# A change to a kernel

A Trainium2 kernel in Tile. Each change is traced through the code before it is run; then its result is given, and at the end why.

## The inputs

From the reference program:

~~~python
D_MODEL = 1024
BATCH = 1
SEQ = 1024
DEPTH = 1
N_META = 16
CHUNK = 128
Q_BLOCK = 128
PAD = CHUNK - N_META
D_SSD = 2 * D_MODEL
SSD_HEAD_DIM = 64
H_SSD = D_SSD // SSD_HEAD_DIM
SSD_GROUPS = 4
D_STATE = 128
CONV_K = 4
CONV_DIM = D_SSD + 2 * SSD_GROUPS * D_STATE
H_ATT = 16
ATT_HEAD_DIM = 64
D_ATT = H_ATT * ATT_HEAD_DIM
N_COLS = D_SSD + CONV_DIM + H_SSD + D_ATT + 3 * D_ATT + H_ATT + 2 * D_MODEL
EPS = 1e-6
PLE_DIM = 256
HEAD_DIM = 64
DIFF_HEADS = 4
DIFF_QK = 2 * HEAD_DIM
DIFF_V = 2 * HEAD_DIM
DIFF_WIDTH = DIFF_HEADS * DIFF_V
DIL_HEADS = 8
DIL_WIDTH = DIL_HEADS * HEAD_DIM
DIL_PATTERNS = ((128, 1), (512, 4), (2048, 16))
MIX_WIDTH = DIFF_WIDTH + DIL_WIDTH
NORM_EPS = 1e-6
MASK_VALUE = -1e30
IN_SPLIT_SIZES = (
    DIFF_HEADS * DIFF_QK,
    DIFF_HEADS * DIFF_QK,
    DIFF_WIDTH,
    DIL_WIDTH,
    DIL_WIDTH,
    DIL_WIDTH,
    MIX_WIDTH,
)
IN_WIDTH = sum(IN_SPLIT_SIZES)
_drawn_inputs = setup_inputs
def setup_inputs(seed=0):
    out = dict(first_inputs(seed))
    for name, value in second_inputs(seed + 1).items():
        if name != "x":
            out[name + "_2"] = value
    return out
def setup_inputs(seed=0):
    import zlib
    import numpy as np
    out = dict(_drawn_inputs(seed))
    spreads = {}
    factors = {'mix_norm_g_2': 6.635,
     'diff_q_norm_g_2': 8.0,
     'diff_k_norm_g_2': 8.0,
     'lambda_q1_2': 6.07,
     'lambda_k1_2': 4.399,
     'lambda_k2_2': 3.909,
     'diff_sub_norm_g_2': 8.0,
     'dil_q_norm_g_2': 8.0,
     'dil_k_norm_g_2': 8.0,
     'ple_norm_g_2': 8.0}
    for name, (base, spread) in spreads.items():
        noise = np.random.default_rng([zlib.crc32(name.encode()), seed]).standard_normal(out[name].shape)
        drawn = base * np.exp(spread * noise) if base else spread * noise
        out[name] = __import__('jax').numpy.asarray(drawn.astype(out[name].dtype))
    for name, factor in factors.items():
        out[name] = (out[name] * factor).astype(out[name].dtype)
    return out
~~~

## The kernel

This version passes the check below. Parts that the changes do not touch are left out, as marked.

~~~python
from contextlib import ExitStack
import numpy as np
import concourse.bass as bass
import concourse.tile as tile
from concourse import mybir
from concourse._compat import with_exitstack
F32 = mybir.dt.float32
F32R = mybir.dt.float32r
BF16 = mybir.dt.bfloat16
AF = mybir.ActivationFunctionType
ALU = mybir.AluOpType
AX = mybir.AxisListType
T = 1024
META = 16
L = T + META
D = 1024
KD = D // 128
SLOT = 1044
EPS = 1e-6
BIG = 1e30
HUGE = 3e38
DIFF_SLOPES = [2.0 ** (-2 * (h + 1)) for h in range(4)]
DIL_SLOPES = [2.0 ** (-(h + 1)) for h in range(8)]
LAM_INIT = 0.2
PIECES_L = [(0, 348), (348, 696), (696, 1040)]
PIECES_T = [(16, 528), (528, 1040)]
MARK = lambda name: None
PARAM_COLS = {}
def _param_layout():
    off = 0
    for name, n in (("norm_pre", 8), ("mix", 8), ("ple", 8), ("conv_w", 96), ("conv_b", 24),
                    ("d_skip", 16), ("ssd_norm", 16), ("gate_bias", 16), ("dqg", 1), ("dkg", 1),
                    ("bqg", 1), ("bkg", 1), ("sub", 1), ("b48", 1), ("sgn", 1)):
        PARAM_COLS[name] = (off, off + n)
        off += n
    return off
NPARAM = _param_layout()
ROW_POST = (0, 1024)
ROW_ALOG = (1024, 1056)
ROW_LAM = (1056, 1312)
NROW = 1312
class Kern:
    def __init__(self, ctx, tc, t, out):
        self.tc, self.nc, self.t, self.out = tc, tc.nc, t, out
        self.big = ctx.enter_context(tc.tile_pool(name="big", bufs=41))
        self.cst = ctx.enter_context(tc.tile_pool(name="cst", bufs=1))
        self.sm = ctx.enter_context(tc.tile_pool(name="sm", bufs=2))
        self.dr = ctx.enter_context(tc.tile_pool(name="dr", bufs=1, space=bass.MemoryType.DRAM))
        self.ps = ctx.enter_context(tc.tile_pool(name="ps", bufs=1, space=bass.MemoryType.PSUM))
        self.n = 0
    def slot(self, name, dt=F32, w=SLOT):
        self.n += 1
        return self.big.tile([128, w], dt, tag="big", name=f"{name}_{self.n}")
    def bank(self):
        return self.ps.tile([128, 512], F32, tag="bank", name="bank", bufs=8)
    def pslot(self, name):
        a, b = PARAM_COLS[name]
        return self.params[:, a:b]
    def mm3(self, ps, lh, ll, rh, rl, start, stop):
        te = self.nc.tensor
        te.matmul(ps, lh, rh, start=start, stop=False)
        te.matmul(ps, lh, rl, start=False, stop=False)
        te.matmul(ps, ll, rh, start=False, stop=stop)
    def split_sb(self, src, hi, lo):
        self.nc.scalar.activation(out=hi, in_=src, func=AF.Copy)
        self.nc.gpsimd.tensor_tensor(out=lo, in0=src, in1=hi.bitcast(F32), op=ALU.subtract)
    def split_ps(self, src, hi, lo, scale=1.0):
        nc = self.nc
        nc.scalar.activation(out=hi, in_=src, func=AF.Copy, scale=scale)
        if scale == 1.0:
            nc.vector.tensor_tensor(out=lo, in0=src, in1=hi.bitcast(F32), op=ALU.subtract)
        else:
            nc.vector.scalar_tensor_tensor(out=lo, in0=src, scalar=scale, in1=hi.bitcast(F32),
                                           op0=ALU.mult, op1=ALU.subtract)
    def plan(self, strips):
        self.wq = strips
        self.wi = 0
        self.wraw = {}
        self.wsp = {}
    def _wload(self, i):
        if i < len(self.wq) and i not in self.wraw and i not in self.wsp:
            key, ap = self.wq[i]
            w = ap.shape[1] * ap.shape[2]
            raw = self.slot("wraw", w=w)
            self.nc.sync.dma_start(out=raw, in_=ap.rearrange("p k c -> p (k c)"))
            self.wraw[i] = raw
    def _wsplit(self, i):
        if i < len(self.wq) and i not in self.wsp:
            self._wload(i)
            raw = self.wraw.pop(i)
            w = raw.shape[1]
            hi = self.slot("whi", F32R, w)
            lo = self.slot("wlo", F32R, w)
            self.split_sb(raw, hi, lo)
            self.wsp[i] = (hi, lo)
    def strip(self, key):
        i = self.wi
        assert self.wq[i][0] == key, (self.wq[i][0], key)
        self.wi += 1
        self._wsplit(i)
        self._wload(i + 1)
        self._wsplit(i + 1)
        self._wload(i + 2)
        hi, lo = self.wsp.pop(i)
        c = self.wq[i][1].shape[2]
        return (hi.rearrange("p (k c) -> p k c", c=c), lo.rearrange("p (k c) -> p k c", c=c))
    def project(self, key, act, pieces, consume, m=128, late=None):
        wh, wl = self.strip(key)
        nk = wh.shape[1]
        for n, (c0, c1) in enumerate(pieces):
            if n and late:
                late()
            ps = self.bank()
            for k in range(nk):
                uh, ul = act(k, c0, c1)
                self.mm3(ps[:m, :c1 - c0], wh[:, k, :m], wl[:, k, :m], uh, ul, k == 0, k == nk - 1)
            consume(ps[:m, :c1 - c0], c0, c1)
            yield 3 * nk * (c1 - c0) / 2.4
    def consts(self):
        nc, t = self.nc, self.t
        cm = self.cst.tile([128, 5, 128], F32, name="cm")
        nc.sync.dma_start(out=cm, in_=t["cm"])
        self.ident, self.U, self.Ls, self.blk, fm = (cm[:, i, :] for i in range(5))
        self.identb = self.cst.tile([128, 128], BF16, name="identb")
        self.maskb = self.cst.tile([128, 128], BF16, name="maskb")
        nc.vector.tensor_copy(out=self.identb, in_=self.ident)
        nc.vector.tensor_copy(out=self.maskb, in_=fm)
        self.ones = self.cst.tile([128, 128], F32, name="ones")
        nc.vector.memset(self.ones, 1.0)
        self.params = self.cst.tile([128, NPARAM], F32, name="params")
        nc.sync.dma_start(out=self.params, in_=t["params"])
        self.alog = self.cst.tile([128, 32], F32, name="alog")
        nc.sync.dma_start(out=self.alog, in_=t["rows"][ROW_ALOG[0]:ROW_ALOG[1]].partition_broadcast(128))
        self.eps = self.cst.tile([128, 1], F32, name="eps")
        nc.vector.memset(self.eps, EPS)
        a, b = PARAM_COLS["conv_w"]
        self.cwh = self.cst.tile([128, 120], F32, name="cwh")
        nc.vector.tensor_scalar(out=self.cwh, in0=self.params[:, a:a + 120], scalar1=0.5, scalar2=None,
                                op0=ALU.mult)
        self.gbh = self.cst.tile([128, 16], F32, name="gbh")
        nc.vector.tensor_scalar(out=self.gbh, in0=self.pslot("gate_bias"), scalar1=0.5, scalar2=None, op0=ALU.mult)
        self.sb48 = self.cst.tile([48, 1], F32, name="sb48")
        nc.vector.tensor_tensor(out=self.sb48, in0=self.pslot("b48")[:48], in1=self.pslot("sgn")[:48],
                                op=ALU.mult)
    def rstd(self, out, ss, n):
        self.nc.scalar.activation(out=out, in_=ss, func=AF.Sqrt, scale=1.0 / n, bias=self.eps[:ss.shape[0]])
        self.nc.vector.reciprocal(out=out, in_=out)
    def u1(self, k, c0, c1):
        return self.uh[k][:, c0:c1], self.ul[k][:, c0:c1]
    def u2(self, k, c0, c1):
        return halves(self.u2t, k, c0, c1)
    def normed_T(self, tiles, gain, act, col0):
        nc = self.nc
        for k in range(KD):
            ps = self.bank()
            w = 0
            for x in tiles:
                r = x.shape[0]
                nc.tensor.transpose(ps[:, w:w + r], x[:, k * 128:(k + 1) * 128], self.ident[:r, :r])
                w += r
            h, l = act(k, col0, col0 + w)
            nc.scalar.activation(out=h, in_=ps[:, :w], func=AF.Copy, scale=gain[:, k:k + 1])
            nc.vector.scalar_tensor_tensor(out=l, in0=ps[:, :w], scalar=gain[:, k:k + 1],
                                           in1=h.bitcast(F32), op0=ALU.mult, op1=ALU.subtract)
    def prologue(self):
# ... lines 166 to 170 left out
        ss = self.cst.tile([128, 9], F32, name="ss0")
# ... lines 172 to 190 left out
    def dt_f(self):
# ... lines 192 to 194 left out
        def consume(ps, c0, c1):
            nc.scalar.activation(out=raw[:48, c0:c1], in_=ps, func=AF.Identity, scale=sgn[:48], bias=self.sb48)
        yield from self.project("w48", self.u1, PIECES_L, consume, m=48)
        ps = self.bank()
# ... lines 199 to 201 left out
        x = cst.tile([128, 9, 48], F32, name="dtx")
# ... lines 203 to 209 left out
        V = nc.vector
        V.tensor_scalar(out=z, in0=e, scalar1=2.0, scalar2=None, op0=ALU.add)
        V.reciprocal(out=z, in_=z)
        V.tensor_tensor(out=z, in0=z, in1=e, op=ALU.mult)
        V.tensor_tensor(out=e, in0=z, in1=z, op=ALU.mult)
        V.tensor_scalar(out=q, in0=e, scalar1=1.0 / 17, scalar2=None, op0=ALU.mult)
        for n in (15, 13, 11, 9, 7, 5, 3):
            V.scalar_tensor_tensor(out=q, in0=q, scalar=1.0 / n, in1=e, op0=ALU.add, op1=ALU.mult)
        V.scalar_tensor_tensor(out=q, in0=q, scalar=1.0, in1=z, op0=ALU.add, op1=ALU.mult)
        V.tensor_scalar(out=x, in0=x, scalar1=0.0, scalar2=None, op0=ALU.max)
        sp = x
        V.scalar_tensor_tensor(out=sp, in0=q, scalar=2.0, in1=x, op0=ALU.mult, op1=ALU.add)
        self.sp = sp
        yield 2000
        ps = self.bank()
        te = nc.tensor
# ... lines 226 to 230 left out
        V.tensor_copy(out=tot[:, 1:, :], in_=ps[:, 128:256].rearrange("p (b h) -> p b h", h=16))
        V.tensor_copy(out=tot[:, 0, :], in_=ps[:, 272:288])
# ... lines 233 to 235 left out
        V.tensor_tensor(out=csp[:, 1:, :], in0=tot[:, :8, :], in1=ps[:, 0:128].rearrange("p (b h) -> p b h", h=16),
                        op=ALU.add)
        V.tensor_copy(out=csp[:16, 0, :], in_=ps[:16, 256:272])
# ... lines 239 to 248 left out
        self.d_csp = self.dr.tile([16, L], F32, name="d_csp")
        nc.sync.dma_start(out=self.d_csp, in_=row[:16, :L])
        yield 2000
        ea = cst.tile([128, 32], F32, name="ea")
        nc.scalar.activation(out=ea, in_=self.alog, func=AF.Exp)
        adt = self.slot("adt", w=288).rearrange("p (b c) -> p b c", c=32)
        V.scalar_tensor_tensor(out=adt, in0=sp[:, :, 0:32], scalar=-1.0,
                               in1=ea.unsqueeze(1).to_broadcast([128, 9, 32]), op0=ALU.mult, op1=ALU.mult)
        ps = self.bank()
        te.matmul(ps[:, 0:256], self.U, adt[:, 1:9, :])
        te.matmul(ps[:, 256:512], self.Ls, adt[:, 1:9, :])
        self.acs = cst.tile([128, 8, 32], F32, name="acs")
        V.tensor_copy(out=self.acs, in_=ps[:, 0:256].rearrange("p (c h) -> p c h", h=32))
        dec = cst.tile([128, 9, 32], F32, name="dec")
        nc.scalar.activation(out=dec[:, 1:, :], in_=ps[:, 256:512].rearrange("p (c h) -> p c h", h=32), func=AF.Exp)
        ps = self.bank()
        te.matmul(ps[:16, 0:32], self.Ls[:16, :16], adt[:16, 0, :])
        nc.scalar.activation(out=dec[:16, 0, :], in_=ps[:16, 0:32], func=AF.Exp)
        self.dec = dec
        arow = self.slot("arow")
# ... lines 269 to 273 left out
        self.d_acs = self.dr.tile([8, 32, 128], F32, name="d_acs")
# ... lines 275 to 278 left out
    def blkcols(b):
        return (0, 16) if b == 0 else (16 + 128 * (b - 1), 128)
    def stack_q(self, src, stacks, c0, c1, scale):
        nc = self.nc
        for j, st in enumerate(stacks):
            a, b = (0, 64) if j == 0 else (64, 128)
            hi = st[0][a:b, c0:c1]
            nc.scalar.activation(out=hi, in_=src[a:b], func=AF.Copy, scale=scale)
            nc.vector.scalar_tensor_tensor(out=st[1][a:b, c0:c1], in0=src[a:b], scalar=scale,
                                           in1=hi.bitcast(F32), op0=ALU.mult, op1=ALU.subtract)
    def move_q(self, stacks, n):
        for j, st in enumerate(stacks):
            a, b = ((0, 64), (64, 128))[j]
            o, p = ((64, 128), (0, 64))[j]
            self.nc.sync.dma_start(out=st[0][o:p, :n].bitcast(F32), in_=st[1][a:b, :n].bitcast(F32))
    def move_k(self, stacks, n):
        for j, st in enumerate(stacks):
            a, b = ((0, 64), (64, 128))[j]
            o, p = ((64, 128), (0, 64))[j]
            self.nc.sync.dma_start(out=st[0][o:p, :n].bitcast(F32), in_=st[1][a:b, :n].bitcast(F32))
            self.nc.sync.dma_start(out=st[1][o:p, :n].bitcast(F32), in_=st[0][a:b, :n].bitcast(F32))
    def v_tokens(self, vT, blocks):
# ... lines 301 to 304 left out
        real = [b for b in blocks if b[1] == 128]
        for g in range(0, len(real), 4):
            ps = self.bank()
            for n, (c0, w) in enumerate(real[g:g + 4]):
                nc.tensor.transpose(ps[:, n * 128:(n + 1) * 128], vT[:, c0:c0 + 128], self.ident)
            nc.scalar.activation(out=v[:, g * 128:g * 128 + 512], in_=ps, func=AF.Copy)
        if len(real) < len(blocks):
            vm = self.sm.tile([16, 128], F32, tag="vm", name="vm", bufs=2)
# ... lines 313 to 316 left out
    def fox_project(self, p, st):
        nc = self.nc
        k = [(self.slot("kx", F32R), self.slot("ky", F32R)) for _ in range(2)]
        yield from self.project(("k", p), self.u1, PIECES_L,
                                lambda ps, c0, c1: self.stack_q(ps, k, c0, c1, 1.0))
        self.move_k(k, L)
        st["k"] = k
        q = [(self.slot("qs", F32R), self.slot("qt", F32R)) for _ in range(2)]
        yield from self.project(("q", p), self.u1, PIECES_T,
                                lambda ps, c0, c1: self.stack_q(ps, q, c0 - 16, c1 - 16, -0.125))
        self.move_q(q, T)
        st["q"] = [s[0] for s in q]
        del q
        vT = self.slot("vT")
        yield from self.project(("v", p), self.u1, PIECES_L,
                                lambda ps, c0, c1: nc.scalar.activation(out=vT[:, c0:c1], in_=ps, func=AF.Copy))
        st["vT"] = vT
    def fox_gate(self, p, st):
        zs = self.slot("zs", w=T)
        st["zs"] = zs
        yield from self.project(("za", p), self.u1, PIECES_T,
                                lambda ps, c0, c1: self.silu2(ps, zs[:, c0 - 16:c1 - 16]))
    def silu2(self, ps, out):
        nc = self.nc
        nc.scalar.activation(out=out, in_=ps, func=AF.Tanh, scale=0.5)
        nc.vector.scalar_tensor_tensor(out=out, in0=out, scalar=1.0, in1=ps, op0=ALU.add, op1=ALU.mult)
    @staticmethod
    def pipeline(n, A, B, C):
        yield A(0)
        for i in range(n):
            if i + 1 < n:
                yield A(i + 1)
            if i + 1 == n:
                yield None
            if i:
                yield C(i - 1)
            yield B(i)
        yield C(n - 1)
    def fox_attend(self, p, st):
        nc, te = self.nc, self.nc.tensor
        cb = []
        for j in range(2):
            c = self.ph.tile([128, L], F32, tag="cb", name="cb", bufs=2)
            nc.sync.dma_start(out=c, in_=self.d_csp[2 * p + j].partition_broadcast(128))
            cb.append(c)
        st["v"], st["vm"] = self.v_tokens(st.pop("vT"), [self.blkcols(b) for b in range(9)])
        y = self.slot("y", w=T)
        Ns, PTs, O = {}, {}, [None]
        def A(i):
            W = 16 + 128 * (i + 1)
            npc = -(-W // 512)
            w = -(-W // npc)
            w += w % 2
            Ns[i] = []
            for j in range(2):
                N = self.slot("N")
                mn = self.sm.tile([128, 3], F32, tag="mn", name="mn", bufs=4)
                qt = st["q"][j][:, i * 128:(i + 1) * 128]
                for c in range(npc):
                    s0, s1 = c * w, min(W, c * w + w)
                    S = self.bank()
                    S = S[:, :s1 - s0]
                    last = c == npc - 1
                    te.matmul(S, qt, st["k"][j][0][:, s0:s1], start=True, stop=False)
                    te.matmul(S, qt, st["k"][j][1][:, s0:s1], start=False, stop=not last)
                    if last:
                        te.matmul(S[:, s1 - s0 - 128:], self.identb, self.maskb, start=False, stop=True)
                    nc.vector.tensor_tensor_reduce(
                        out=N[:, s0:s1], in0=cb[j][:, s0:s1], in1=S, scale=1.0,
                        scalar=mn[:, c - 1:c] if c else HUGE, op0=ALU.add, op1=ALU.min, accum_out=mn[:, c:c + 1])
                nc.scalar.activation(out=N[:, :W], in_=N[:, :W], func=AF.Exp, scale=-1.0, bias=mn[:, npc - 1:npc],
                                     accum_out=self.lall[:, 2 * p + j, i:i + 1])
                Ns[i].append(N)
            return 4 * max(W, 512) / 2.4
        def B(i):
            PTs[i] = []
            for j in range(2):
                pt = self.slot("pt", w=1024)
                pm = self.sm.tile([16, 128], F32, tag="pm", name="pm", bufs=4)
                N = Ns[i][j]
                ps = self.bank()
                te.transpose(ps[:16, :128], N[:, 0:16], self.ident)
                nc.vector.tensor_copy(out=pm, in_=ps[:16, :128])
                self.transposes(N, 16, i + 1, pt)
                PTs[i].append((pt, pm))
            del Ns[i]
            return 2 * (i + 2) * 109
        def C(i):
            if i % 4 == 0:
                O[0] = self.bank()
            for b in range(i + 2):
                for j in range(2):
                    pt, pm = PTs[i][j]
                    o = O[0][64 * j:64 * j + 64, (i % 4) * 128:(i % 4 + 1) * 128]
                    c = slice(64 * j, 64 * j + 64)
                    if b == 0:
                        te.matmul(o, st["vm"][:, c], pm, start=True, stop=False)
                    else:
                        te.matmul(o, st["v"][:, b - 1, c], pt[:, (b - 1) * 128:b * 128], start=False, stop=b == i + 1)
            del PTs[i]
            if i % 4 == 3:
                c = slice((i - 3) * 128, (i + 1) * 128)
                nc.vector.scalar_tensor_tensor(out=y[:, c], in0=O[0], scalar=0.5, in1=st["zs"][:, c], op0=ALU.mult,
                                               op1=ALU.mult)
            return (i + 2) * 110
        yield from self.pipeline(8, A, B, C)
        nc.sync.dma_start(out=self.d_yatt[p], in_=y)
    def transposes(self, N, off, nb, pt):
        nc = self.nc
        for g in range(0, nb, 4):
            n = min(4, nb - g)
            ps = self.bank()
            for b in range(n):
                c = off + (g + b) * 128
                nc.tensor.transpose(ps[:, b * 128:(b + 1) * 128], N[:, c:c + 128], self.ident)
            self.evac(pt[:, g * 128:(g + n) * 128], ps[:, :n * 128])
    def evac(self, out, ps):
        self.ev = getattr(self, "ev", 0) + 1
        if self.ev % 2:
            self.nc.scalar.activation(out=out, in_=ps, func=AF.Copy)
        else:
            self.nc.vector.tensor_copy(out=out, in_=ps)
    def conv_strip(self, j):
        nc, V = self.nc, self.nc.vector
        raw = self.slot("raw")
        nc.vector.memset(raw[:, 0:3], 0.0)
        yield from self.project(("xbc", j), self.u1, PIECES_L,
                                lambda ps, c0, c1: nc.scalar.activation(out=raw[:, 3 + c0:3 + c1], in_=ps, func=AF.Copy))
        acc = self.slot("acc")
        w = lambda k: self.cwh[:, k * 24 + j:k * 24 + j + 1]
        nc.scalar.activation(out=acc[:, :L], in_=raw[:, 3:3 + L], func=AF.Identity, scale=w(3),
                             bias=self.cwh[:, 96 + j:97 + j])
        for k in (0, 1, 2):
            V.scalar_tensor_tensor(out=acc[:, :L], in0=raw[:, k:k + L], scalar=w(k), in1=acc[:, :L], op0=ALU.mult,
                                   op1=ALU.add)
        nc.scalar.activation(out=raw[:, :L], in_=acc[:, :L], func=AF.Tanh)
        V.scalar_tensor_tensor(out=acc[:, :L], in0=raw[:, :L], scalar=1.0, in1=acc[:, :L], op0=ALU.add, op1=ALU.mult)
        return acc
    def ssd_project(self, g, st):
        st["B"] = yield from self.conv_strip(16 + g)
        st["C"] = yield from self.conv_strip(20 + g)
        st["x"] = []
        for q in range(4):
            a = yield from self.conv_strip(4 * g + q)
            st["x"].append(a)
    def ssd_chunks(self, g, st):
        nc, te, V, G = self.nc, self.nc.tensor, self.nc.vector, self.nc.gpsimd
        hs = slice(8 * g, 8 * g + 8)
        y = [self.slot("yq", w=T) for _ in range(4)]
        st["y"] = y
        h = None
        def hview(a):
            return a.rearrange("p (h d) -> p h d", d=64)
        def tokens(c, c0, w):
# ... lines 471 to 473 left out
            xdt = self.ph.tile([128, 512], F32, tag="xdt", name="xdt", bufs=2)
            V.tensor_tensor(out=hview(xdt[:w]), in0=hview(ps[:w]),
                            in1=self.sp[:w, c, hs].unsqueeze(2).to_broadcast([w, 8, 64]), op=ALU.mult)
            if c == 8:
                return xdt, None, None
            pb = self.bank()
            te.transpose(pb[:w, :128], st["B"][:, c0:c0 + w], self.ident)
            bt = self.sm.tile([128, 128], F32, tag="bt", name="bt", bufs=2)
            nc.scalar.activation(out=bt[:w], in_=pb[:w, :128], func=AF.Copy)
            xdd = self.ph.tile([128, 512], F32, tag="xdd", name="xdd", bufs=2)
            G.tensor_tensor(out=hview(xdd[:w]), in0=hview(xdt[:w]),
                            in1=self.dec[:w, c, hs].unsqueeze(2).to_broadcast([w, 8, 64]), op=ALU.mult)
            return xdt, xdd, bt
        def state(bt, xdd, w):
            ps = self.bank()
            te.matmul(ps, bt[:w], xdd[:w])
            return ps
        r8 = lambda a: a.rearrange("p (h l) -> p h l", l=128)
        def prep(c):
            c0 = 16 + 128 * c
            cols = slice(c0, c0 + 128)
            ab = self.slot("ab", w=1024)
            nc.sync.dma_start(out=ab, in_=self.d_acs[c, hs].rearrange("h l -> (h l)").partition_broadcast(128))
# ... lines 497 to 499 left out
            cbm = self.sm.tile([128, 128], F32, tag="cbm", name="cbm", bufs=2)
            V.tensor_tensor(out=cbm, in0=self.U, in1=ps[:, :128], op=ALU.mult)
            E = self.slot("E", w=1024)
            nc.scalar.activation(out=E, in_=ab, func=AF.Exp)
            for k in range(8):
                V.tensor_scalar(out=ab[:, k * 128:(k + 1) * 128], in0=ab[:, k * 128:(k + 1) * 128],
                                scalar1=self.acs[:, c, 8 * g + k:8 * g + k + 1], scalar2=0.0, op0=ALU.subtract,
                                op1=ALU.min)
            nc.scalar.activation(out=ab, in_=ab, func=AF.Exp)
            V.tensor_tensor(out=r8(ab), in0=r8(ab), in1=cbm.unsqueeze(1).to_broadcast([128, 8, 128]), op=ALU.mult)
            ce = self.ph.tile([128, 1024], F32, tag="cb", name="ce", bufs=2)
            G.tensor_tensor(out=r8(ce), in0=r8(E), in1=st["C"][:, cols].unsqueeze(1).to_broadcast([128, 8, 128]),
                            op=ALU.mult)
            return ab, E, ce, xdt, xdd, bt
# ... lines 514 to 516 left out
        ps = state(bt, xdd, 16)
        h = self.ph.tile([128, 512], F32, tag="h", name="h", bufs=2)
        nc.scalar.activation(out=h, in_=ps, func=AF.Copy)
        yield 1000
        for c in range(8):
            cols = slice(16 + 128 * c, 144 + 128 * c)
            ab, E, ce, xdt, xdd, bt = nx
            if c < 7:
# ... lines 525 to 527 left out
            for k in range(0, 8, 2):
                for w, x, first in ((xdt, ab, True), (h, ce, False)):
                    for e in range(2):
                        te.matmul(yp[64 * e:64 * e + 64, k * 64:k * 64 + 128], w[:, (k + e) * 64:(k + e + 1) * 64],
                                  x[:, (k + e) * 128:(k + e + 1) * 128], start=first, stop=not first)
            for q in range(4):
                V.scalar_tensor_tensor(out=y[q][:, c * 128:(c + 1) * 128], in0=st["x"][q][:, cols],
                                       scalar=self.pslot("d_skip")[:, 4 * g + q:4 * g + q + 1],
                                       in1=yp[:, q * 128:(q + 1) * 128], op0=ALU.mult, op1=ALU.add)
            if c < 7:
                ps = state(bt, xdd, 128)
                hn = self.ph.tile([128, 512], F32, tag="h", name="h", bufs=2)
                G.tensor_tensor(out=hview(hn), in0=hview(h), in1=r8(E)[:, :, 127:128].to_broadcast([128, 8, 64]),
                                op=ALU.mult)
                V.tensor_tensor(out=hn, in0=hn, in1=ps, op=ALU.add)
                h = hn
            yield 1800
    def ssd_z(self, g, st):
        st["zs"] = []
        for q in range(4):
            zs = self.slot("zq", w=T)
            st["zs"].append(zs)
            yield from self.project(("zs", 4 * g + q), self.u1, PIECES_T,
                                    lambda ps, c0, c1: self.silu2(ps, zs[:, c0 - 16:c1 - 16]))
    def ssd_gate(self, g, st):
        nc, V, G = self.nc, self.nc.vector, self.nc.gpsimd
        acc = None
        for q in range(4):
# ... lines 556 to 558 left out
            if q:
                G.tensor_tensor(out=acc, in0=acc, in1=zs, op=ALU.add)
            else:
                acc = zs
            nc.sync.dma_start(out=self.d_yssd[4 * g + q], in_=y)
        st["acc"] = acc
    def ssd_ssq(self, g, st):
        nc = self.nc
        acc = st.pop("acc")
        row = self.slot("ssrow", w=T)
        for hf in range(2):
            ps = self.bank()
            nc.tensor.matmul(ps[:1, :], self.ones[:, 0:1], acc[:, hf * 512:(hf + 1) * 512])
            nc.scalar.activation(out=row[:1, hf * 512:(hf + 1) * 512], in_=ps[:1, :], func=AF.Sqrt, scale=1.0 / 512,
                                 bias=self.eps[:1])
        nc.vector.reciprocal(out=row[:1], in_=row[:1, :T])
        nc.sync.dma_start(out=self.d_rs[g:g + 1], in_=row[:1])
    def inv_rows(self, n, dst):
        nc = self.nc
        l = self.lall[:, :n, :].rearrange("p h i -> p (h i)")
        nc.vector.reciprocal(out=l, in_=l)
        ps = self.bank()
        nc.tensor.transpose(ps[:8 * n, :128], l, self.ident)
        lr = self.sm.tile([128, 128], F32, tag="lr", name="lr", bufs=1)
        nc.scalar.activation(out=lr[:8 * n], in_=ps[:8 * n, :128], func=AF.Copy)
        nc.sync.dma_start(out=dst.rearrange("h (i t) -> (h i) t", t=128), in_=lr[:8 * n])
    def gates(self, ms):
        nc = self.nc
        for m in ms:
            gt = self.slot("gt", w=T)
            yield from self.project(
                ("g", m), self.u1, PIECES_T,
                lambda ps, c0, c1: nc.scalar.activation(out=gt[:, c0 - 16:c1 - 16], in_=ps, func=AF.Tanh, scale=0.5,
                                                        bias=self.gbh[:, m:m + 1]))
            nc.sync.dma_start(out=self.d_gate[m], in_=gt)
    def load_y(self, g):
        nc, V = self.nc, self.nc.vector
        norm = self.pslot("ssd_norm")
        out = []
        for k in range(4):
            raw = self.slot("yl", w=T)
            if g >= 2:
# ... lines 601 to 605 left out
                V.scalar_tensor_tensor(out=raw, in0=raw, scalar=norm[:, k:k + 1], in1=rb, op0=ALU.mult, op1=ALU.mult)
            else:
                p = 4 * g + k
                rb = self.slot("rb", w=T)
# ... lines 610 to 617 left out
    def merge_out(self, ys):
        nc, V, G, t = self.nc, self.nc.vector, self.nc.gpsimd, self.t
        A = [self.slot("A", w=T) for _ in range(8)]
        mg = [[None] * 8 for _ in range(2)]
        for g in range(6):
            nx = None
            gen = self.load_y(g + 1) if g < 5 else iter(())
            for m in range(8):
                if m % 2 == 0:
                    nx = next(gen, nx)
                if g == 5 and m == 4:
                    wo = self.load_wide(t["w_out"], 0)
                gt = self.slot("gt", w=T)
                nc.sync.dma_start(out=gt, in_=self.d_gate[m + (8 if g < 2 else 0)])
                wh, wl = self.strip(("proj", g, m))
                for hf in range(2):
                    c = slice(512 * hf, 512 * hf + 512)
                    a = A[m][:, c]
                    ps = self.bank()
                    for k in range(4):
                        self.mm3(ps, wh[:, k, :], wl[:, k, :], ys[k][0][:, c], ys[k][1][:, c], k == 0, k == 3)
                    dst = a if g == 0 else gt[:, c]
                    V.scalar_tensor_tensor(out=dst, in0=gt[:, c], scalar=1.0, in1=ps, op0=ALU.add, op1=ALU.mult)
                    if g:
                        G.tensor_tensor(out=a, in0=a, in1=dst, op=ALU.add)
                    if g == 5:
                        s = self.slot("mg", F32R, 1024)
                        nc.scalar.activation(out=s[:, :512], in_=a, func=AF.Copy, scale=0.5)
                        V.scalar_tensor_tensor(out=s[:, 512:], in0=a, scalar=0.5, in1=s[:, :512].bitcast(F32),
                                               op0=ALU.mult, op1=ALU.subtract)
                        mg[hf][m] = s
            ys = nx
        del A, nx, gt, a, s, dst
        MARK("w_out")
        post = self.slot("post", w=D)
        nc.sync.dma_start(out=post, in_=t["rows"][ROW_POST[0]:ROW_POST[1]].partition_broadcast(128))
        self.u2t = [None, None]
        proj = [[None] * 4 for _ in range(2)]
        def finish(hf):
            self.u2t[hf] = [self.slot("u2", F32R, 1024) for _ in range(KD)]
            self.normed_T(proj[hf], self.pslot("mix"), self.u2, hf * 512)
            proj[hf] = None
        for hf, i, ch, ps in self.wide_product(t["w_out"], mg, wo):
# ... lines 661 to 674 left out
            ss = self.sm.tile([128, 2], F32, tag="ss", name="ss", bufs=4)
            nc.scalar.activation(out=j, in_=pr, func=AF.Square, accum_out=ss[:, 0:1])
            self.rstd(ss[:, 0:1], ss[:, 0:1], D)
            V.scalar_tensor_tensor(out=pr, in0=pr, scalar=ss[:, 0:1], in1=post, op0=ALU.mult, op1=ALU.mult)
            G.tensor_tensor(out=x, in0=x, in1=pr, op=ALU.add)
            nc.sync.dma_start(out=self.d_x1[n], in_=x)
            nc.scalar.activation(out=j, in_=x, func=AF.Square, accum_out=ss[:, 1:2])
            self.rstd(ss[:, 1:2], ss[:, 1:2], D)
            V.tensor_scalar(out=pr, in0=x, scalar1=ss[:, 1:2], scalar2=None, op0=ALU.mult)
        return lambda: finish(1)
    def wide_product(self, w, act, wo):
        nx = None
        for hf, ch in ((0, 0), (0, 1), (1, 1), (1, 0)):
            if nx is not None:
                wo, nx = nx, None
            for i in range(4):
# ... lines 691 to 693 left out
                for k in range(8):
                    h, l = halves(act, k, hf * 512 + i * 128, hf * 512 + i * 128 + 128)
                    self.mm3(ps, h, l, wo[k][0], wo[k][1], k == 0, k == 7)
                yield hf, i, ch, ps
    def load_wide(self, w, ch):
        out = []
        for k in range(w.shape[0] // 128):
            raw = self.slot("wl", w=512)
            self.nc.sync.dma_start(out=raw, in_=w[k * 128:(k + 1) * 128, ch * 512:(ch + 1) * 512])
            s = self.slot("wo", F32R, 1024)
            self.split_sb(raw, s[:, :512], s[:, 512:])
            out.append((s[:, :512], s[:, 512:]))
        return out
    def qk_strip(self, key, gain, scale, stacks, late=None):
        nc, V = self.nc, self.nc.vector
        raw = self.slot("qraw", w=T)
        r = self.slot("qr", w=T)
        def consume(ps, c0, c1):
            nc.scalar.activation(out=raw[:, c0:c1], in_=ps, func=AF.Copy)
            nc.scalar.activation(out=r[:, c0:c1], in_=ps, func=AF.Square)
        yield from self.project(key, self.u2, [(0, 512), (512, 1024)], consume, late=late)
        for c0 in (0, 512):
            c = slice(c0, c0 + 512)
            ps = self.bank()
            nc.tensor.matmul(ps, self.blk, r[:, c])
            nc.scalar.activation(out=r[:, c], in_=ps, func=AF.Sqrt, scale=1.0, bias=self.eps)
        V.reciprocal(out=r, in_=r)
        V.scalar_tensor_tensor(out=raw, in0=raw, scalar=gain, in1=r, op0=ALU.mult, op1=ALU.mult)
        self.stack_q(raw, stacks, 0, T, scale)
        yield 1700
    def pair_project(self, kind, p, st, late=None):
        nc = self.nc
        d = kind == "d"
        g = (self.pslot("dqg"), self.pslot("dkg")) if d else (self.pslot("bqg"), self.pslot("bkg"))
        k = [(self.slot("kx", F32R), self.slot("ky", F32R)) for _ in range(2)]
        yield from self.qk_strip((kind + "k", p), g[1], 1.0, k, late)
        self.move_k(k, T)
        st["k"] = k
        q = [(self.slot("qs", F32R), self.slot("qt", F32R)) for _ in range(2)]
        sc = -0.125 / DIFF_SLOPES[p] if d else -0.125
        yield from self.qk_strip((kind + "q", p), g[0], sc, q)
        self.move_q(q, T)
        st["q"] = [s[0] for s in q]
        del q
        vT = self.slot("vT")
        yield from self.project((kind + "v", p), self.u2, [(0, 512), (512, 1024)],
                                lambda ps, c0, c1: nc.scalar.activation(out=vT[:, c0:c1], in_=ps, func=AF.Copy))
        st["vT"] = vT
    def scores(self, st, j, i, bias, scale, lsum):
        nc, te = self.nc, self.nc.tensor
        N = self.slot("N", w=T)
        mn = self.sm.tile([128, 3], F32, tag="mn", name="mn", bufs=4)
        o = 896 - 128 * i
        for c in range(2):
            S = self.bank()
            cs = slice(c * 512, (c + 1) * 512)
            for v in range(2):
                te.matmul(S, st["q"][j][:, i * 128:(i + 1) * 128], st["k"][j][v][:, cs], start=v == 0, stop=v == 1)
            nc.vector.tensor_tensor_reduce(
                out=N[:, cs], in0=bias[:, o + c * 512:o + (c + 1) * 512], in1=S, scale=scale,
                scalar=mn[:, 0:1] if c else HUGE, op0=ALU.add, op1=ALU.min, accum_out=mn[:, c:c + 1])
        nc.scalar.activation(out=N, in_=N, func=AF.Exp, scale=-1.0, bias=mn[:, 1:2], accum_out=lsum)
        return N
    def diff_attend(self, p, st):
        nc, te, V = self.nc, self.nc.tensor, self.nc.vector
        y = self.slot("yd", w=T)
        Ws, PTs, O = {}, {}, [None]
        st["v"], _ = self.v_tokens(st.pop("vT"), [(128 * b, 128) for b in range(8)])
        def A(i):
            l = self.sm.tile([128, 4], F32, tag="ld", name="ld", bufs=3)
            l0 = self.lall[:, p, i:i + 1]
            P = [self.scores(st, j, i, self.dist, DIFF_SLOPES[p], l[:, 1:2] if j else l0) for j in range(2)]
            Ws[i] = (P, l, l0)
            return 8 * 216
        def B(i):
            P, l, l0 = Ws.pop(i)
            V.reciprocal(out=l[:, 1:2], in_=l[:, 1:2])
            V.scalar_tensor_tensor(out=l[:, 1:2], in0=l[:, 1:2], scalar=self.nlam, in1=l0, op0=ALU.mult, op1=ALU.mult)
            V.scalar_tensor_tensor(out=P[0], in0=P[1], scalar=l[:, 1:2], in1=P[0], op0=ALU.mult, op1=ALU.add)
            pt = self.slot("pt", w=1024)
            self.transposes(P[0], 0, 8, pt)
            PTs[i] = pt
            return 8 * 109
        def C(i):
            pt = PTs.pop(i)
            if i % 4 == 0:
                O[0] = self.bank()
            for b in range(8):
                te.matmul(O[0][:, (i % 4) * 128:(i % 4 + 1) * 128], st["v"][:, b, :], pt[:, b * 128:(b + 1) * 128],
                          start=b == 0, stop=b == 7)
            if i % 4 == 3:
                nc.scalar.activation(out=y[:, (i - 3) * 128:(i + 1) * 128], in_=O[0], func=AF.Copy)
            return 8 * 218
        yield from self.pipeline(8, A, B, C)
        nc.sync.dma_start(out=self.d_y2[p], in_=y)
    def dil_attend(self, p, st):
        nc, te = self.nc, self.nc.tensor
        bias = []
        for j in range(2):
            b = self.ph.tile([128, 1920], F32, tag="tab", name="tab", bufs=3)
            nc.sync.dma_start(out=b, in_=self.t["tab"][2 * p + j])
            bias.append(b)
        y = self.slot("yb", w=T)
        Ns, PTs, O = {}, {}, [None]
        st["v"], _ = self.v_tokens(st.pop("vT"), [(128 * b, 128) for b in range(8)])
        def A(i):
            Ns[i] = [self.scores(st, j, i, bias[j], 1.0, self.lall[:, 4 + 2 * p + j, i:i + 1]) for j in range(2)]
            return 8 * 216
        def B(i):
            PTs[i] = []
            for j in range(2):
                pt = self.slot("pt", w=1024)
                self.transposes(Ns[i][j], 0, 8, pt)
                PTs[i].append(pt)
            del Ns[i]
            return 16 * 109
        def C(i):
            if i % 4 == 0:
                O[0] = self.bank()
            for b in range(8):
                for j in range(2):
                    te.matmul(O[0][64 * j:64 * j + 64, (i % 4) * 128:(i % 4 + 1) * 128],
                              st["v"][:, b, 64 * j:64 * j + 64], PTs[i][j][:, b * 128:(b + 1) * 128],
                              start=b == 0, stop=b == 7)
            del PTs[i]
            if i % 4 == 3:
                nc.scalar.activation(out=y[:, (i - 3) * 128:(i + 1) * 128], in_=O[0], func=AF.Copy)
            return 8 * 110
        yield from self.pipeline(8, A, B, C)
        nc.sync.dma_start(out=self.d_y2[4 + p], in_=y)
    def lam_value(self):
        nc, V = self.nc, self.nc.vector
        lv = self.cst.tile([128, 256], F32, name="lv")
        nc.sync.dma_start(out=lv, in_=self.t["rows"][ROW_LAM[0]:ROW_LAM[1]].partition_broadcast(128))
        pr = self.cst.tile([128, 2, 64], F32, name="lpr")
        v = lv.rearrange("p (a b c) -> p a b c", a=2, b=2)
        V.tensor_tensor(out=pr, in0=v[:, :, 0, :], in1=v[:, :, 1, :], op=ALU.mult)
        s = self.cst.tile([128, 2], F32, name="lsm")
        V.tensor_reduce(out=s, in_=pr, op=ALU.add, axis=AX.X)
        nc.scalar.activation(out=s, in_=s, func=AF.Exp)
        self.lam = self.cst.tile([128, 1], F32, name="lam")
        V.tensor_tensor(out=self.lam, in0=s[:, 0:1], in1=s[:, 1:2], op=ALU.subtract)
        self.nlam = self.cst.tile([128, 1], F32, name="nlam")
        V.tensor_scalar(out=self.nlam, in0=self.lam, scalar1=LAM_INIT, scalar2=-1.0, op0=ALU.add, op1=ALU.mult)
        self.subg = self.cst.tile([128, 1], F32, name="subg")
        V.tensor_scalar(out=self.subg, in0=self.pslot("sub"), scalar1=0.5 * (1.0 - LAM_INIT), scalar2=None,
                        op0=ALU.mult)
    def tail(self):
        nc, te, V, G, t = self.nc, self.nc.tensor, self.nc.vector, self.nc.gpsimd, self.t
        yt = [[None] * 8 for _ in range(2)]
        pre = {}
        def load(k):
# ... lines 846 to 848 left out
            if k < 4:
                nc.sync.dma_start(out=rb, in_=self.d_rl2[k].partition_broadcast(128))
                V.tensor_tensor(out=y, in0=y, in1=rb, op=ALU.mult)
                nc.scalar.activation(out=rb, in_=y, func=AF.Square)
            else:
                for j in range(2):
                    nc.sync.dma_start(out=rb[64 * j:64 * j + 64],
# ... lines 856 to 858 left out
        def subnorm(k):
            y, rb = pre[k]
            for c in (slice(0, 512), slice(512, 1024)):
                ps = self.bank()
                te.matmul(ps, self.ones, rb[:, c])
                nc.scalar.activation(out=rb[:, c], in_=ps, func=AF.Sqrt, scale=1.0 / 128, bias=self.eps)
            V.reciprocal(out=rb, in_=rb)
            V.scalar_tensor_tensor(out=y, in0=y, scalar=self.subg, in1=rb, op0=ALU.mult, op1=ALU.mult)
        zt = {}
        def combine(k):
            y, _ = pre.pop(k)
            zs = zt.pop(k)
            V.tensor_tensor(out=zs, in0=zs, in1=y, op=ALU.mult)
            for h in range(2):
                s = self.slot("yt", F32R, 1024)
                self.split_sb(zs[:, h * 512:(h + 1) * 512], s[:, :512], s[:, 512:])
                yt[h][k] = s
        def zproj(k):
            zs = zt[k] = self.slot("zs2", w=T)
            run(self.project(("z", k), self.u2, [(0, 512), (512, 1024)],
                             lambda ps, c0, c1: self.silu2(ps, zs[:, c0:c1])))
        zproj(4)
        self.inv_rows(12, self.d_rl2)
# ... lines 882 to 914 left out
        def finish(hf):
            u3[hf] = [self.slot("u3", F32R, 1024) for _ in range(KD)]
            self.normed_T(raw[hf], self.pslot("ple"), lambda k, a, b: halves(u3, k, a, b), hf * 512)
            raw[hf] = None
        for hf, i, ch, ps in self.wide_product(t["w_out_2"], yt, wo):
# ... lines 920 to 929 left out
            if ch != hf:
# ... lines 931 to 933 left out
                ss = self.sm.tile([128, 2], F32, tag="ss", name="ss", bufs=4)
# ... lines 935 to 939 left out
        def load_p(hf):
            ph[hf] = []
            for k in range(2):
                r = self.slot("pT", w=512)
                nc.sync.dma_start(out=r, in_=t["pT"][k][:, hf * 512:hf * 512 + 512])
                s = self.slot("ph", F32R, 1024)
                self.split_sb(r, s[:, :512], s[:, 512:])
                ph[hf].append(s)
        wp = {}
        for hf, i, ch, ps in self.wide_product(t["w_gate"], u3, wg):
# ... lines 950 to 970 left out
    def build(self, dbg=None, stop=None):
        nc, t = self.nc, self.t
        S = []
# ... lines 974 to 992 left out
        self.d_yatt = self.dr.tile([8, 128, T], F32, name="d_yatt")
        self.d_yssd = self.dr.tile([16, 128, T], F32, name="d_yssd")
        self.d_y2 = self.dr.tile([8, 128, T], F32, name="d_y2")
        self.d_gate = self.dr.tile([16, 128, T], F32, name="d_gate")
        self.d_rs = self.dr.tile([4, T], F32, name="d_rs")
        self.d_rl = self.dr.tile([16, T], F32, name="d_rl")
        self.d_rl2 = self.dr.tile([12, T], F32, name="d_rl2")
        self.d_x1 = self.dr.tile([8, 128, D], F32, name="d_x1")
        self.lall = self.cst.tile([128, 16, 8], F32, name="lall")
        phx = ExitStack()
        self.ph = phx.enter_context(self.tc.tile_pool(name="ph1", bufs=1))
# ... lines 1004 to 1007 left out
        st = {}
# ... lines 1009 to 1052 left out
        self.ph = phx.enter_context(self.tc.tile_pool(name="ph3", bufs=1))
        self.dist = self.ph.tile([128, 1920], F32, tag="tab", name="dist", bufs=3)
# ... lines 1055 to 1072 left out
def halves(t, k, c0, c1):
    h = c0 // 512
    a, b = c0 - 512 * h, c1 - 512 * h
    return t[h][k][:, a:b], t[h][k][:, 512 + a:512 + b]
def run(g):
    for _ in g:
        pass
def merge(a, b, ratio, stop=False):
    ta = tb = 0.0
    da = db = held = False
# ... lines 1083 to 1097 left out
_SHAPES = [("x", (T, D)), ("meta_tokens", (META, D)), ("cm", (128, 5, 128)), ("params", (128, NPARAM)),
# ... lines 1099 to 1103 left out
def kernel_body(ctx: ExitStack, tc: tile.TileContext, t, out):
    with tc.manual_schedule():
        Kern(ctx, tc, t, out).build()
def _strips(w):
    k, n = w.shape
    return np.ascontiguousarray(w.reshape(k // 128, 128, n // 128, 128).transpose(2, 1, 0, 3))
def _cols(v):
    return v.reshape(-1, 128).T
# ... lines 1112 to 1153 left out
def kernel(**inputs):
# ... lines 1155 to 1159 left out
    data = layout(inputs)
    arrays, args = {}, {}
    for name, shape in _SHAPES:
# ... lines 1163 to 1165 left out
        args[name] = nc.dram_tensor(f"in_{name}_dram", v.shape, _mybir.dt.from_np(v.dtype), kind="ExternalInput").ap()
    out = nc.dram_tensor("out_0_dram", (1, T, D), F32, kind="ExternalOutput").ap()
# ... lines 1168 to 1172 left out
~~~

## The check

Each version is built for the chip and then run in the instruction-level simulator with its race detector on. The run must end, and the outputs must be finite and agree with the reference within bounds. A version can fail by a data race, a semaphore race, a deadlock, NaN or inf, wrong values, a read of memory that it has not written, or a refusal by the build. The simulator fills memory that was never written with NaN and refuses most reads of bytes that still belong to an earlier tile. Tile gives a tile its slot at its first write; tiles of one tag take their slots in the order in which the code first writes them, while other ready work may be reordered; a deadlock over slots is found when the kernel is built.

## Change 1, to the kernel above

~~~diff
--- before.py
+++ after.py
@@ -52,7 +52,9 @@
         self.n += 1
         return self.big.tile([128, w], dt, tag="big", name=f"{name}_{self.n}")
     def bank(self):
-        return self.ps.tile([128, 512], F32, tag="bank", name="bank", bufs=8)
+        return self.ps.tile([128, 512], F32, tag="bank", name="bank", bufs=4)
+    def bank2(self):
+        return self.ps.tile([128, 2, 512], F32, tag="bank2", name="bank2", bufs=2)
     def pslot(self, name):
         a, b = PARAM_COLS[name]
         return self.params[:, a:b]
@@ -364,27 +366,29 @@
         Ns, PTs, O = {}, {}, [None]
         def A(i):
             W = 16 + 128 * (i + 1)
-            npc = -(-W // 512)
-            w = -(-W // npc)
-            w += w % 2
+            n = -(-W // 512)
+            w = -(-W // (2 * n)) * 2
             Ns[i] = []
             for j in range(2):
                 N = self.slot("N")
-                mn = self.sm.tile([128, 3], F32, tag="mn", name="mn", bufs=4)
+                mn = self.sm.tile([128, 2], F32, tag="mn", name="mn", bufs=4)
                 qt = st["q"][j][:, i * 128:(i + 1) * 128]
-                for c in range(npc):
-                    s0, s1 = c * w, min(W, c * w + w)
-                    S = self.bank()
-                    S = S[:, :s1 - s0]
-                    last = c == npc - 1
-                    te.matmul(S, qt, st["k"][j][0][:, s0:s1], start=True, stop=False)
-                    te.matmul(S, qt, st["k"][j][1][:, s0:s1], start=False, stop=not last)
-                    if last:
-                        te.matmul(S[:, s1 - s0 - 128:], self.identb, self.maskb, start=False, stop=True)
+                for g, pcs in enumerate(((0, 1), (2,)) if n == 3 else (range(n),)):
+                    S = self.bank2() if len(pcs) == 2 else self.bank().unsqueeze(1)
+                    for x, c in enumerate(pcs):
+                        s0, s1 = c * w, min(W, c * w + w)
+                        o = S[:, x, :s1 - s0]
+                        last = c == n - 1
+                        te.matmul(o, qt, st["k"][j][0][:, s0:s1], start=True, stop=False)
+                        te.matmul(o, qt, st["k"][j][1][:, s0:s1], start=False, stop=not last)
+                        if last:
+                            te.matmul(o[:, s1 - s0 - 128:], self.identb, self.maskb, start=False, stop=True)
+                    s0, m = pcs[0] * w, len(pcs)
+                    v = lambda a: a[:, s0:s1].rearrange("p (a b) -> p a b", a=m)
                     nc.vector.tensor_tensor_reduce(
-                        out=N[:, s0:s1], in0=cb[j][:, s0:s1], in1=S, scale=1.0,
-                        scalar=mn[:, c - 1:c] if c else HUGE, op0=ALU.add, op1=ALU.min, accum_out=mn[:, c:c + 1])
-                nc.scalar.activation(out=N[:, :W], in_=N[:, :W], func=AF.Exp, scale=-1.0, bias=mn[:, npc - 1:npc],
+                        out=v(N), in0=v(cb[j]), in1=S[:, :, :(s1 - s0) // m], scale=1.0,
+                        scalar=mn[:, 0:1] if g else HUGE, op0=ALU.add, op1=ALU.min, accum_out=mn[:, g:g + 1])
+                nc.scalar.activation(out=N[:, :W], in_=N[:, :W], func=AF.Exp, scale=-1.0, bias=mn[:, g:g + 1],
                                      accum_out=self.lall[:, 2 * p + j, i:i + 1])
                 Ns[i].append(N)
             return 4 * max(W, 512) / 2.4
@@ -421,7 +425,7 @@
             return (i + 2) * 110
         yield from self.pipeline(8, A, B, C)
         nc.sync.dma_start(out=self.d_yatt[p], in_=y)
-    def transposes(self, N, off, nb, pt):
+    def transposes(self, N, off, nb, pt, act=False):
         nc = self.nc
         for g in range(0, nb, 4):
             n = min(4, nb - g)
@@ -429,10 +433,10 @@
             for b in range(n):
                 c = off + (g + b) * 128
                 nc.tensor.transpose(ps[:, b * 128:(b + 1) * 128], N[:, c:c + 128], self.ident)
-            self.evac(pt[:, g * 128:(g + n) * 128], ps[:, :n * 128])
-    def evac(self, out, ps):
+            self.evac(pt[:, g * 128:(g + n) * 128], ps[:, :n * 128], act)
+    def evac(self, out, ps, act=False):
         self.ev = getattr(self, "ev", 0) + 1
-        if self.ev % 2:
+        if act or self.ev % 2:
             self.nc.scalar.activation(out=out, in_=ps, func=AF.Copy)
         else:
             self.nc.vector.tensor_copy(out=out, in_=ps)
@@ -639,7 +643,7 @@
                     dst = a if g == 0 else gt[:, c]
                     V.scalar_tensor_tensor(out=dst, in0=gt[:, c], scalar=1.0, in1=ps, op0=ALU.add, op1=ALU.mult)
                     if g:
-                        G.tensor_tensor(out=a, in0=a, in1=dst, op=ALU.add)
+                        V.tensor_tensor(out=a, in0=a, in1=dst, op=ALU.add)
                     if g == 5:
                         s = self.slot("mg", F32R, 1024)
                         nc.scalar.activation(out=s[:, :512], in_=a, func=AF.Copy, scale=0.5)
@@ -742,17 +746,17 @@
     def scores(self, st, j, i, bias, scale, lsum):
         nc, te = self.nc, self.nc.tensor
         N = self.slot("N", w=T)
-        mn = self.sm.tile([128, 3], F32, tag="mn", name="mn", bufs=4)
+        mn = self.sm.tile([128, 2], F32, tag="mn", name="mn", bufs=4)
         o = 896 - 128 * i
+        S = self.bank2()
         for c in range(2):
-            S = self.bank()
-            cs = slice(c * 512, (c + 1) * 512)
             for v in range(2):
-                te.matmul(S, st["q"][j][:, i * 128:(i + 1) * 128], st["k"][j][v][:, cs], start=v == 0, stop=v == 1)
-            nc.vector.tensor_tensor_reduce(
-                out=N[:, cs], in0=bias[:, o + c * 512:o + (c + 1) * 512], in1=S, scale=scale,
-                scalar=mn[:, 0:1] if c else HUGE, op0=ALU.add, op1=ALU.min, accum_out=mn[:, c:c + 1])
-        nc.scalar.activation(out=N, in_=N, func=AF.Exp, scale=-1.0, bias=mn[:, 1:2], accum_out=lsum)
+                te.matmul(S[:, c, :], st["q"][j][:, i * 128:(i + 1) * 128], st["k"][j][v][:, c * 512:(c + 1) * 512],
+                          start=v == 0, stop=v == 1)
+        nc.vector.tensor_tensor_reduce(
+            out=N, in0=bias[:, o:o + 1024], in1=S.rearrange("p a b -> p (a b)"), scale=scale, scalar=HUGE,
+            op0=ALU.add, op1=ALU.min, accum_out=mn[:, 0:1])
+        nc.scalar.activation(out=N, in_=N, func=AF.Exp, scale=-1.0, bias=mn[:, 0:1], accum_out=lsum)
         return N
     def diff_attend(self, p, st):
         nc, te, V = self.nc, self.nc.tensor, self.nc.vector
@@ -771,7 +775,7 @@
             V.scalar_tensor_tensor(out=l[:, 1:2], in0=l[:, 1:2], scalar=self.nlam, in1=l0, op0=ALU.mult, op1=ALU.mult)
             V.scalar_tensor_tensor(out=P[0], in0=P[1], scalar=l[:, 1:2], in1=P[0], op0=ALU.mult, op1=ALU.add)
             pt = self.slot("pt", w=1024)
-            self.transposes(P[0], 0, 8, pt)
+            self.transposes(P[0], 0, 8, pt, act=True)
             PTs[i] = pt
             return 8 * 109
         def C(i):
~~~

### Trace

1. The diff, hunk by hunk.
 - `bank()` goes from 8 buffers to 4. The new `bank2()` is `[128, 2, 512]` F32, tag "bank2", 2 buffers.
 - `fox_attend.A`: new width formula, `mn` narrowed to 2 columns, two pieces sharing one `bank2` tile, one reduction per group on a 3-D view.
 - `transposes`/`evac` gain `act`, which forces ScalarE.
 - `merge_out`: the accumulate `a += dst` moves from GpSimd to VectorE.
 - `scores`: one `bank2` tile, one 1024-wide reduction, `mn[:, 0:1]` as bias.
 - `diff_attend.B` passes `act=True`.

2. PSUM space. A "bank" tile is 512 × 4 = 2048 B, one bank; four take 8192 B. A "bank2" tile is 2 × 512 × 4 = 4096 B; two take 8192 B. The sum is 16384 B per partition, exactly the 16 KiB that the Trainium skill's PSUM page gives. Tile sizes are whole banks, so `S[:, 0, :]` and `S[:, 1, :]` each fill one bank. The space fits with nothing spare.

3. Piece widths in `A`, by hand.
 - i=0: W=144, n=1, w = ceil(144/2)·2 = 144.
 - i=2: W=400, n=1, w=400.
 - i=3: W=528, n=2, w = ceil(528/4)·2 = 264; pieces 0–264 and 264–528.
 - i=6: W=912, n=2, w=456; pieces 0–456 and 456–912.
 - i=7: W=1040, n=3, w = ceil(1040/6)·2 = 348; pieces 0–348, 348–696, 696–1040 (344 wide).
 No piece exceeds 512, so each matmul output stays in one bank. Both pieces of a pair have equal width in every trip: 264, 328, 392, 456, and 348 for the first pair at i=7.

4. Could the joint view cover the wrong columns? After the inner loop `s1` is the end of the group's last piece, and `s0, m = pcs[0] * w, len(pcs)` resets the start. At i=3 this is 0–528 with m=2, rearranged to 2×264; `S[:, :, :(s1 - s0) // m]` is 2×264. At i=7, g=0 gives 0–696, 2×348; g=1 gives 696–1040, 1×344, against `bank().unsqueeze(1)` cut to 344. At n=1 it is 1×W. Element (a, b) of `N` is column s0 + a·w + b, matching piece a in bank a. The lambda `v` is called in the same trip, so late binding does no harm. Nothing unwritten in a bank's remainder is read.

5. The mask. `last = c == n - 1` selects the last piece, and `o[:, s1 - s0 - 128:]` is its final 128 columns: offset 16 at i=0, 136 at i=3, 216 at i=7. These are the diagonal block in each case. The stop flags follow: other pieces stop on the second matmul, the last one on the mask matmul.

6. Does the second piece's `start=True` damage the first? The skill's PSUM page says the first matmul clears bits over the whole 2 KiB bank it writes and no other. Each piece owns its bank, so `S[:, 1, ...]` leaves `S[:, 0, ...]` alone. Clearing touches bits, not data, in any case.

7. The running minimum. For n≤2 there is one group: seed HUGE, result `mn[:, 0:1]`, bias `mn[:, g:g + 1]` with g=0. At i=7, g=1 is seeded from `mn[:, 0:1]`, writes `mn[:, 1:2]`, and the bias reads column 1. The width 2 suffices; both users of tag "mn" now have shape `[128, 2]`. Each minimum column is written before its reader.

8. Operand legality. `tensor_tensor_reduce` has one PSUM tensor input (`in1`), with `in0` and `out` in SBUF; the one-PSUM-input limit holds. The read now spans two banks. The skill's advanced-details page states that TRN2 allows reading multiple PSUM banks with a single instruction. Whether the builder treats the 3-D form with `accum_out` as a reduction over both free dimensions is not printed; the accumulator is per partition, and no printed line restricts it.

9. `scores`. For c=0 and 1, two matmuls each write 512 columns into bank c with start/stop true/true over v. Then `S.rearrange("p a b -> p (a b)")` is 1024 contiguous columns. The bias slice starts at 896 − 128i: 896 at i=0 (ending 1920, the table's width), 384 at i=4, 0 at i=7 (ending 1024). `N` is 1024 wide. `bias=mn[:, 0:1]` is the single result. The same minimum is obtained without chaining.

10. Could a PE write collide with the VectorE read? The reduction reads both pieces in `S`, so Tile's dependency tracking orders it after both pieces' matmuls. A later `bank2` tile takes the slot only after release. Different live tiles occupy different banks, so no bank pair is shared.

11. Can four "bank" slots deadlock? `project` calls `late()` before taking its bank and consumes it before yielding. `A` takes a bank only for single pieces and reduces it at once. `transposes` evacuates each bank before taking the next. `C` keeps `O[0]` over four trips, one slot. In `ssd_chunks` the data lifetimes overlap little: `tokens` consumes its product before `pb`, and `yp` is read before `state`. By last use, one `O` plus one or two others stay under four.
 The question is sharper if slots follow Python references: a suspended `ssd_chunks` still names `ps` and `yp`, and `tokens` then adds `ps` and `pb`, already four. Tile's releases depend on a tile's accessors, so last use is the better-supported reading, but lines of `merge`, `build` and `wide_product` are left out, and this remains the chief uncertainty.

12. "bank2" has two slots, and each tile is written and reduced within one `A` or `scores` call. A call needs one at a time; the second lets j=1 start early. No cycle follows.

13. `evac` with `act=True` uses ScalarE for PSUM to SBUF, which is legal; the counter only alternates later engine choice. In `merge_out`, `V.tensor_tensor(out=a, in0=a, in1=dst)` has both inputs in SBUF from partition 0, so no quadrant difference. Its neighbour above writes `dst` on VectorE; the skill warns that the automatic DRAIN after every DVE op does not make that read safe, and Tile tracks the read-after-write and emits the wait. At g=5 the ScalarE copy of `a` gets its dependency on the new writer.

14. Weighing. Widths, masks, minima, banks and operands all close. The riskiest new access is the two-bank reduction over `S[:, :, :(s1 - s0) // m]`, closed by equal pair widths and the stated multi-bank read. The remaining doubt is a slot deadlock with four banks, which the printed lines do not establish. The forecast is a pass.

Verdict before the run: it passes the check (chance of passing: 73 in 100).

### Result

The version passed the check.

## Why change 1 passed

A near version read memory that it had not written, or went out of bounds:

~~~text
RuntimeError: Attempt to read data for sbuf tensor N_101_1164 (id: 151) accessed memory that's partially uninitialized
~~~

From that version to this one:

~~~diff
--- before.py
+++ after.py
@@ -368,5 +368,5 @@
             W = 16 + 128 * (i + 1)
             n = -(-W // 512)
-            w = W // n + (W // n) % 2
+            w = -(-W // (2 * n)) * 2
             Ns[i] = []
             for j in range(2):
~~~

The easiest place to break is the piece width in `A`. The pieces must tile all `W` columns, because the Exp reads `N[:, :W]` and the mask is placed from the end of the last piece. `w = -(-W // (2 * n)) * 2` rounds up to an even number, so `n * w` is never below `W`. At i=7, W=1040 and n=3 give w=348; the pieces are 0–348, 348–696 and 696–1040, all written.

The near version used `w = W // n + (W // n) % 2`. There 1040 // 3 is 346, already even, so w=346 and the third piece stops at min(1040, 1038) = 1038. Columns 1038 and 1039 of `N` are never written, yet the Exp reads them. That fits the message naming an `N` tensor as "partially uninitialized"; the message gives no trip, but i=7 is the only one whose pieces differ between the two formulas. The two-piece trips give equal widths under both formulas: 264, 328, 392, 456.

The rule comes from the code: pieces must reach `W`. The joint read of two banks in one instruction is allowed by the Trainium skill's page on advanced engine details, and the pair has equal widths, which the `a=m` view needs.

On a chip. No chip run of this version is shown, and a pass in the simulator leaves that open.

The trace in hindsight. The forecast was right. Step 3 decided it: it ran i=7 to 348, 348 and 344, ending at 1040, and step 4 matched those widths to the joint view. Step 9 is false in "start/stop true/true over v": the flags are start True, stop False for v=0, then start False, stop True for v=1; the accumulation is still complete. The other widths, mask offsets and bank bytes recount correctly. Step 11 rested on left-out lines and on a guess between last use and Python references; the pass settles that four "bank" slots do not deadlock in the build. Step 8's doubt about the 3-D reduction with `accum_out` is settled for the checker only.

To carry over. When a loop over pieces gets a new width formula, check that the piece count times the width reaches the full length on the trip where the division leaves a remainder, since a later read spans the whole length.
